# A change to a kernel

A Trainium2 kernel in Tile. Each change is traced through the code before it is run; then its result is given, and at the end why.

## The inputs

From the reference program:

~~~python
D_MODEL = 4096
BATCH = 1
SEQ = 256
DEPTH = 1
D_MIX = D_MODEL
D_GLA = D_MIX // 2
D_S5 = D_MIX - D_GLA
GLA_HEADS = 4
GLA_DK_TOTAL = D_GLA // 2
GLA_DK = GLA_DK_TOTAL // GLA_HEADS
GLA_DV = D_GLA // GLA_HEADS
GLA_GATE_RANK = 16
GLA_GATE_TAU = 16.0
GLA_CHUNK = 64
S5_GROUP = 16
S5_GROUPS = D_S5 // S5_GROUP
S5_STATE = 64
S5_DT_MIN = 1e-3
S5_DT_MAX = 1e-1
DEEPNORM_ALPHA = (2.0 * DEPTH) ** 0.25
DEEPNORM_BETA = (8.0 * DEPTH) ** -0.25
NORM_EPS = 1e-5
SPLIT_IDX = (
    GLA_DK_TOTAL,
    2 * GLA_DK_TOTAL,
    2 * GLA_DK_TOTAL + D_GLA,
    2 * GLA_DK_TOTAL + D_GLA + GLA_GATE_RANK,
    2 * GLA_DK_TOTAL + 2 * D_GLA + GLA_GATE_RANK,
    2 * GLA_DK_TOTAL + 2 * D_GLA + GLA_GATE_RANK + D_S5,
)
D_IN = 2 * GLA_DK_TOTAL + 2 * D_GLA + GLA_GATE_RANK + 2 * D_S5
kernel_name = 'hymba_gla_s5_deepnorm_adaln'
_first_inputs = setup_inputs
_narrow_inputs = setup_inputs
~~~

The reference program's inputs, by name, type and shape:

~~~text
x: float32 [1, 256, 4096]
c: float32 [1, 4096]
w_ada: float32 [1, 4096, 12288]
b_ada: float32 [1, 12288]
w_in: float32 [1, 4096, 10256]
w_gla_gate: float32 [1, 16, 1024]
b_gla_gate: float32 [1, 1024]
gla_norm_g: float32 [1, 512]
s5_lambda_re: float32 [1, 128, 64]
s5_lambda_im: float32 [1, 128, 64]
s5_log_dt: float32 [1, 128]
s5_b_re: float32 [1, 128, 64, 16]
s5_b_im: float32 [1, 128, 64, 16]
s5_c_re: float32 [1, 128, 16, 64]
s5_c_im: float32 [1, 128, 16, 64]
s5_d: float32 [1, 2048]
w_glu: float32 [1, 2048, 2048]
b_glu: float32 [1, 2048]
w_out: float32 [1, 4096, 4096]
ln_g: float32 [1, 4096]
ln_b: float32 [1, 4096]
~~~

## The kernel

This version passes the check below.

~~~python
import math
from contextlib import ExitStack, contextmanager
import numpy as np
import concourse.bass as bass
import concourse.tile as tile
from concourse import mybir
from concourse._compat import with_exitstack
F32 = mybir.dt.float32
F32R = mybir.dt.float32r
I32 = mybir.dt.int32
U32 = mybir.dt.uint32
AF = mybir.ActivationFunctionType
ALU = mybir.AluOpType
PSUM = bass.MemoryType.PSUM
P = 128
D = 4096
SEQ = 256
NH = 4
CH = 64
NCH = SEQ // CH
TAU = 16.0
DK_SCALE = 256 ** -0.5
DV = 512
EPS = 1e-5
ALPHA = 2.0 ** 0.25
NPAIR = 64
NB = 4
SPS, RAWS, HIS, LOS, T0 = 20, 6, 3, 3, 5
LATE, BG_LATE = 60, 100
ADA_LEAD = 1
RATES, PAUSE = (1.3, 0.92), 9
GATE_RATES = (1.2, 0.4, 1, 0.9, 0.6)
PAIRED = (6, 7, 7, 7, 7, 8, 7)
KINDS = (
    [c for i in range(4) for c in (("u", i), ("zs", i))]
    + [("qk", 0), ("va", 0), ("vb", 0), ("zg", 0)]
    + [c for h in range(1, 4) for c in (("qk", h), ("v", h), ("zg", h))]
)
WIDTHS = {"va": 256, "vb": 272}
FIRST_V = KINDS.index(("vb", 0))
S5_AT = KINDS.index(("qk", 0))
TAGS = {"rows": ("gr", 1), "x": ("s2", 4), "ta": ("s2", 4), "w1": ("s2", 4), "lam": ("s2", 4), "bc": ("s1", 2), "sc1": ("s0", 2), "sc2": ("s0", 2)}
COL0 = {"v": 2048, "zg": 4112, "u": 6160, "zs": 8208}
class Emit:
    def __init__(self, tc, ctx, io):
        self.tc, self.nc, self.io = tc, tc.nc, io
        pool = lambda name, bufs, **k: ctx.enter_context(tc.tile_pool(name=name, bufs=bufs, **k))
        self.cp = pool("cp", 1)
        self.sp = pool("sp", SPS)
        self.bp = pool("bp", 1)
        self.rp = pool("rp", RAWS)
        self.wp = pool("wp", HIS)
        self.tp = pool("tp", 1)
        self.dp = pool("dp", 1, space=bass.MemoryType.DRAM)
        self.mm = pool("mm", 2, space=PSUM)
        self.px = pool("px", 2, space=PSUM)
        self.pz = pool("pz", 2, space=PSUM)
        self.n = 0
    def nm(self, s):
        self.n += 1
        return f"{s}_{self.n}"
    def slot(self, shape, dt=F32, name="s"):
        return self.sp.tile(shape, dt, tag="s4", name=self.nm(name))
    def raw(self, shape, src):
        t = self.rp.tile(shape, F32, tag="raw", name=self.nm("raw"))
        self.nc.sync.dma_start(out=t, in_=src)
        return t
    def banks(self):
        return self.mm.tile([P, 2, 512], F32, tag="mm", name=self.nm("mm"))
    def xbank(self, shape=(P, 512)):
        return self.px.tile(list(shape), F32, tag="px", name=self.nm("px"))
    def zbank(self, shape=(P, 512)):
        return self.pz.tile(list(shape), F32, tag="pz", name=self.nm("pz"))
    def tmp(self, shape, tag):
        n = int(np.prod(shape[1:]))
        slot, bufs = TAGS.get(tag) or (("g2", 4) if n > 64 else ("t0", T0))
        return self.tp.tile(list(shape), F32, tag=slot, name=self.nm(tag), bufs=bufs)
    @contextmanager
    def later(self, n):
        self.tc.cur_priority = self.tc.cur_priority + n
        yield
        self.tc.cur_priority = self.tc.cur_priority - n
    def split(self, src):
        nc = self.nc
        hi = self.wp.tile(list(src.shape), F32R, tag="hi", name=self.nm("hi"))
        lo = self.wp.tile(list(src.shape), F32R, tag="lo", name=self.nm("lo"), bufs=LOS)
        nc.scalar.copy(out=hi, in_=src)
        nc.vector.tensor_tensor(out=lo, in0=src, in1=hi.bitcast(F32), op=ALU.subtract)
        return hi, lo
    def consts(self):
        nc, cp, io = self.nc, self.cp, self.io
        def load(name, shape, src):
            t = cp.tile(shape, F32, name=name)
            nc.sync.dma_start(out=t, in_=src)
            return t
        self.ct = load("ct", [P, 32], io["c_col"])
        self.silu_c = cp.tile([P, 32], F32, name="silu_c")
        nc.scalar.activation(out=self.silu_c, in_=self.ct, func=AF.Silu)
        self.ones = cp.tile([P, 1], F32, name="ones")
        nc.vector.memset(self.ones, 1.0)
        self.bada = load("bada", [P, 2, 32], io["b_ada_ss"])
        self.bglu = load("bglu", [P, 16], io["b_glu"])
        self.bgate = load("bgate", [P, 8], io["b_gla_gate"])
        self.ident = load("ident", [P, P], io["ident"])
        self.eye4 = load("eye4", [P, 32], io["eye4"])
        self.causal = load("causal", [P, P], io["causal"])
        self.smask = load("smask", [P, SEQ], io["smask"])
        self.dcol = load("dcol", [32, 64], io["s5_d"])
        self.gg = load("gg", [P, DV // P], io["gla_norm_g"])
    def ada_sums(self, piece):
        nc = self.nc
        self.rows = rows = self.tmp([P, 1024], "rows")
        for kt in range(32):
            t = self.raw([P, 1024], self.io["ada"][piece, kt])
            c = self.silu_c[:, kt : kt + 1]
            if kt == 0:
                nc.vector.tensor_scalar(out=rows, in0=t, scalar1=c, scalar2=None, op0=ALU.mult)
            else:
                nc.vector.scalar_tensor_tensor(out=rows, in0=t, scalar=c, in1=rows, op0=ALU.mult, op1=ALU.add)
            yield
    def ada_steps(self, unit):
        nc, io = self.nc, self.io
        xs = [self.tmp([P, 2, SEQ], "x") for _ in range(2)]
        for i in range(2):
            nc.gpsimd.dma_start(out=xs[i], in_=io["xT"][:, unit * 4 + 2 * i : unit * 4 + 2 * i + 2, :])
        yield from self.ada_sums(unit)
        ps = self.xbank([P, 2, 4, 64])[:, :, :, 0]
        for s in range(2):
            for kt in range(4):
                nc.tensor.matmul(ps[:, s, kt : kt + 1], lhsT=self.rows[:, 512 * s + kt * P : 512 * s + kt * P + P],
                                 rhs=self.ones[:, 0:1], start=True, stop=True)
        m1 = self.tmp([P, 2, 4], "m1")
        nc.vector.tensor_tensor(out=m1, in0=ps, in1=self.bada[:, :, unit * 4 : unit * 4 + 4], op=ALU.add)
        nc.vector.tensor_scalar(out=m1[:, 1], in0=m1[:, 1], scalar1=1.0, scalar2=None, op0=ALU.add)
        hi = self.slot([P, 4, SEQ], F32R, "hhi")
        lo = self.slot([P, 4, SEQ], F32R, "hlo")
        for kt in range(4):
            x = xs[kt // 2][:, kt % 2]
            nc.scalar.activation(out=x, in_=x, func=AF.Identity, scale=m1[:, 1, kt : kt + 1], bias=m1[:, 0, kt : kt + 1])
            nc.scalar.copy(out=hi[:, kt], in_=x)
            nc.vector.tensor_tensor(out=lo[:, kt], in0=x, in1=hi[:, kt].bitcast(F32), op=ALU.subtract)
        self.h[unit] = (hi, lo)
        yield
    def alloc_acc(self):
        acc = lambda name, n: [self.slot([P, 2, 512], name=name) for _ in range(n)]
        zsu = self.bp.tile([P, 8, 2, 512], F32, tag="b32", name="zsu")
        self.acc = {"qk": acc("qk", NH), "v": acc("v", NH), "zg": acc("zg", NH),
                    "zs": [zsu[:, i] for i in range(4)], "u": [zsu[:, 4 + i] for i in range(4)]}
        self.glr = self.cp.tile([P, 2, 16], F32, name="glr")
        self.glrt = self.cp.tile([16, SEQ], F32, name="glrt")
        self.zsd = self.dp.tile([P, 16, SEQ], F32, tag="zsd", name="zsd")
    def win_chunk(self, idx, units, first, last):
        nc, io = self.nc, self.io
        kind, i = KINDS[idx]
        w = WIDTHS.get(kind, 512)
        ps = self.banks()
        for n, unit in enumerate(units):
            hhi, hlo = self.h[unit]
            for half in range(2):
                src = io[f"w_{kind}"][2 * unit + half] if kind in WIDTHS else io["w_in"][idx - 2 * (idx > FIRST_V), 2 * unit + half]
                whi, wlo = self.split(self.raw([P, 2, w], src))
                todo = [(m, kt, t, r) for ts in (((hhi, whi), (hlo, whi)), ((hhi, wlo),)) for m in range(2) for kt in range(2) for t, r in ts]
                begun, left = set(), [t[0] for t in todo]
                for m, kt, t, r in todo:
                    left.remove(m)
                    st = n + half == 0 and m not in begun
                    en = n == len(units) - 1 and half == 1 and m not in left
                    begun.add(m)
                    nc.tensor.matmul(ps[:, m, 0:w], lhsT=t[:, 2 * half + kt, m * P : m * P + P], rhs=r[:, kt], start=st, stop=en)
        if kind == "va":
            parts = [(self.acc["v"][0][:, :, 0:256], ps[:, :, 0:256])]
        elif kind == "vb":
            parts = [(self.acc["v"][0][:, :, 256:512], ps[:, :, 0:256]), (self.glr, ps[:, :, 256:272])]
        else:
            parts = [(self.acc[kind][i], ps)]
        for d, p in parts:
            if first:
                nc.scalar.copy(out=d, in_=p)
            else:
                nc.vector.tensor_tensor(out=d, in0=p, in1=d, op=ALU.add)
        if not last:
            return
        dst = parts[0][0]
        if kind == "zg":
            nc.scalar.activation(out=dst, in_=dst, func=AF.Silu)
        if kind == "zs":
            for half in range(2):
                st = self.tmp([P, 2, SEQ], "zst")
                nc.scalar.activation(out=st, in_=self.turned(dst, 2 * half), func=AF.Silu)
                nc.gpsimd.dma_start(out=self.zsd[:, 4 * i + 2 * half : 4 * i + 2 * half + 2], in_=st)
        if kind == "u":
            self.s5_u4(i)
        if kind == "vb":
            tp = self.xbank()[0:16, 0:SEQ]
            for m in range(2):
                nc.tensor.transpose(out=tp[:, m * P : m * P + P], in_=self.glr[:, m], identity=self.ident)
            nc.scalar.copy(out=self.glrt, in_=tp)
    def turned(self, src, t0):
        tp = self.xbank([P, 2, SEQ])
        for t in range(2):
            for m in range(2):
                self.nc.tensor.transpose(out=tp[:, t, m * P : m * P + P], in_=src[:, m, (t0 + t) * P : (t0 + t + 1) * P], identity=self.ident)
        return tp
    def exp_exact(self, out, x, t):
        v = self.nc.vector
        C = 12582912.0
        xc, n, r, p, b = t
        v.tensor_scalar(out=xc, in0=x, scalar1=-170.0, scalar2=170.0, op0=ALU.max, op1=ALU.min)
        v.tensor_scalar(out=n, in0=xc, scalar1=math.log2(math.e), scalar2=C, op0=ALU.mult, op1=ALU.add)
        v.tensor_scalar(out=n, in0=n, scalar1=-C, scalar2=None, op0=ALU.add)
        v.scalar_tensor_tensor(out=r, in0=n, scalar=-0.693359375, in1=xc, op0=ALU.mult, op1=ALU.add)
        v.scalar_tensor_tensor(out=r, in0=n, scalar=2.12194440e-4, in1=r, op0=ALU.mult, op1=ALU.add)
        v.tensor_scalar(out=p, in0=r, scalar1=1.0 / 5040, scalar2=None, op0=ALU.mult)
        for k in (720, 120, 24, 6, 2, 1):
            v.scalar_tensor_tensor(out=p, in0=p, scalar=1.0 / k, in1=r, op0=ALU.add, op1=ALU.mult)
        v.tensor_scalar(out=p, in0=p, scalar1=1.0, scalar2=None, op0=ALU.add)
        for _ in range(2):
            v.tensor_scalar(out=xc, in0=n, scalar1=-126.0, scalar2=127.0, op0=ALU.max, op1=ALU.min)
            v.tensor_tensor(out=n, in0=n, in1=xc, op=ALU.subtract)
            v.tensor_scalar(out=xc, in0=xc, scalar1=127.0, scalar2=8388608.0, op0=ALU.add, op1=ALU.mult)
            v.tensor_copy(out=b, in_=xc)
            v.tensor_tensor(out=p, in0=p, in1=b.bitcast(F32), op=ALU.mult)
        v.tensor_copy(out=out, in_=p)
    def sincos(self, sin, cos, z, t):
        v = self.nc.vector
        C = 12582912.0
        k, r, r2, s, c, m, a, b = t
        v.tensor_scalar(out=k, in0=z, scalar1=2.0 / math.pi, scalar2=C, op0=ALU.mult, op1=ALU.add)
        v.tensor_scalar(out=k, in0=k, scalar1=-C, scalar2=None, op0=ALU.add)
        v.scalar_tensor_tensor(out=r, in0=k, scalar=-1.5703125, in1=z, op0=ALU.mult, op1=ALU.add)
        v.scalar_tensor_tensor(out=r, in0=k, scalar=-4.837512969970703125e-4, in1=r, op0=ALU.mult, op1=ALU.add)
        v.scalar_tensor_tensor(out=r, in0=k, scalar=-7.54978995489188216e-8, in1=r, op0=ALU.mult, op1=ALU.add)
        v.tensor_tensor(out=r2, in0=r, in1=r, op=ALU.mult)
        v.tensor_scalar(out=s, in0=r2, scalar1=-1.9515295891e-4, scalar2=8.3321608736e-3, op0=ALU.mult, op1=ALU.add)
        v.tensor_tensor(out=s, in0=s, in1=r2, op=ALU.mult)
        v.scalar_tensor_tensor(out=s, in0=s, scalar=-1.6666654611e-1, in1=r2, op0=ALU.add, op1=ALU.mult)
        v.tensor_tensor(out=s, in0=s, in1=r, op=ALU.mult)
        v.tensor_tensor(out=s, in0=s, in1=r, op=ALU.add)
        v.tensor_scalar(out=c, in0=r2, scalar1=2.443315711809948e-5, scalar2=-1.388731625493765e-3, op0=ALU.mult, op1=ALU.add)
        v.tensor_tensor(out=c, in0=c, in1=r2, op=ALU.mult)
        v.scalar_tensor_tensor(out=c, in0=c, scalar=4.166664568298827e-2, in1=r2, op0=ALU.add, op1=ALU.mult)
        v.scalar_tensor_tensor(out=c, in0=c, scalar=-0.5, in1=r2, op0=ALU.add, op1=ALU.mult)
        v.tensor_scalar(out=c, in0=c, scalar1=1.0, scalar2=None, op0=ALU.add)
        v.tensor_scalar(out=m, in0=k, scalar1=0.25, scalar2=C, op0=ALU.mult, op1=ALU.add)
        v.tensor_scalar(out=m, in0=m, scalar1=-C, scalar2=None, op0=ALU.add)
        v.scalar_tensor_tensor(out=m, in0=m, scalar=-4.0, in1=k, op0=ALU.mult, op1=ALU.add)
        v.tensor_tensor(out=a, in0=m, in1=m, op=ALU.mult)
        v.tensor_scalar(out=a, in0=a, scalar1=1.0, scalar2=None, op0=ALU.is_equal)
        v.tensor_scalar(out=b, in0=a, scalar1=-1.0, scalar2=1.0, op0=ALU.mult, op1=ALU.add)
        v.tensor_tensor(out=r, in0=a, in1=c, op=ALU.mult)
        v.tensor_tensor(out=r2, in0=b, in1=s, op=ALU.mult)
        v.tensor_tensor(out=r, in0=r, in1=r2, op=ALU.add)
        v.tensor_scalar(out=k, in0=m, scalar1=-0.5, scalar2=None, op0=ALU.is_lt)
        v.scalar_tensor_tensor(out=k, in0=m, scalar=1.5, in1=k, op0=ALU.is_gt, op1=ALU.add)
        v.tensor_scalar(out=k, in0=k, scalar1=-2.0, scalar2=1.0, op0=ALU.mult, op1=ALU.add)
        v.tensor_tensor(out=sin, in0=r, in1=k, op=ALU.mult)
        v.tensor_tensor(out=r, in0=a, in1=s, op=ALU.mult)
        v.tensor_tensor(out=r2, in0=b, in1=c, op=ALU.mult)
        v.tensor_tensor(out=r, in0=r, in1=r2, op=ALU.add)
        v.tensor_scalar(out=k, in0=m, scalar1=0.5, scalar2=None, op0=ALU.is_gt)
        v.scalar_tensor_tensor(out=k, in0=m, scalar=-1.5, in1=k, op0=ALU.is_lt, op1=ALU.add)
        v.tensor_scalar(out=k, in0=k, scalar1=-2.0, scalar2=1.0, op0=ALU.mult, op1=ALU.add)
        v.tensor_tensor(out=cos, in0=r, in1=k, op=ALU.mult)
    def cmul(self, out, a, b, t):
        v = self.nc.vector
        v.tensor_tensor(out=t, in0=a[:, 0:1].broadcast_to([P, 2, 64]), in1=b, op=ALU.mult)
        v.tensor_tensor(out=out, in0=a[:, 1:2].broadcast_to([P, 2, 64]), in1=b[:, ::-1], op=ALU.mult)
        v.tensor_tensor(out=out[:, 0], in0=t[:, 0], in1=out[:, 0], op=ALU.subtract)
        v.tensor_tensor(out=out[:, 1], in0=t[:, 1], in1=out[:, 1], op=ALU.add)
    def s5_params(self):
        nc, cp = self.nc, self.cp
        v = nc.vector
        lam = self.tmp([P, 3, 64], "lam")
        nc.gpsimd.dma_start(out=lam, in_=self.io["s5_lam"])
        sc = self.slot([P, 13, 64], name="s5scratch")
        ib = sc[:, 12].bitcast(I32)
        lr, li, ld = lam[:, 0], lam[:, 1], lam[:, 2]
        s = [sc[:, i] for i in range(12)]
        dt, zr, zi, mag = s[0], s[1], s[2], s[3]
        self.exp_exact(dt, ld, (s[4], s[5], s[6], s[7], ib))
        v.tensor_tensor(out=zr, in0=lr, in1=dt, op=ALU.mult)
        v.tensor_tensor(out=zi, in0=li, in1=dt, op=ALU.mult)
        self.exp_exact(mag, zr, (s[4], s[5], s[6], s[7], ib))
        self.pw = cp.tile([P, 3, 4, 64], F32, name="pw")
        self.af = cp.tile([P, 3, 4, 64], F32, name="af")
        self.a4 = cp.tile([P, 2, 2, 64], F32, name="a4")
        pw, af, a4 = self.pw, self.af, self.a4
        sn, cs = s[0], s[1]
        self.sincos(sn, cs, zi, s[4:12])
        a = sc[:, 10:12]
        v.tensor_tensor(out=a[:, 0], in0=mag, in1=cs, op=ALU.mult)
        v.tensor_tensor(out=a[:, 1], in0=mag, in1=sn, op=ALU.mult)
        den, nr, t, w = s[2], s[3], s[4], s[5]
        ni = a[:, 1]
        v.tensor_tensor(out=den, in0=lr, in1=lr, op=ALU.mult)
        v.tensor_tensor(out=t, in0=li, in1=li, op=ALU.mult)
        v.tensor_tensor(out=den, in0=den, in1=t, op=ALU.add)
        v.reciprocal(out=den, in_=den)
        v.tensor_scalar(out=nr, in0=a[:, 0], scalar1=-1.0, scalar2=None, op0=ALU.add)
        f = af[:, 0:2, 0]
        v.tensor_tensor(out=t, in0=nr, in1=lr, op=ALU.mult)
        v.tensor_tensor(out=w, in0=ni, in1=li, op=ALU.mult)
        v.tensor_tensor(out=t, in0=t, in1=w, op=ALU.add)
        v.tensor_tensor(out=f[:, 0], in0=t, in1=den, op=ALU.mult)
        v.tensor_tensor(out=t, in0=ni, in1=lr, op=ALU.mult)
        v.tensor_tensor(out=w, in0=nr, in1=li, op=ALU.mult)
        v.tensor_tensor(out=t, in0=t, in1=w, op=ALU.subtract)
        v.tensor_tensor(out=f[:, 1], in0=t, in1=den, op=ALU.mult)
        t2 = sc[:, 6:8]
        for k in range(1, 4):
            self.cmul(af[:, 0:2, k], a, af[:, 0:2, k - 1], t2)
        v.tensor_copy(out=pw[:, 1:3, 3], in_=a)
        for k in range(2, -1, -1):
            self.cmul(pw[:, 1:3, k], a, pw[:, 1:3, k + 1], t2)
        for o, i in ((pw[:, 0], pw[:, 2]), (af[:, 1], af[:, 1]), (af[:, 2], af[:, 0])):
            v.tensor_scalar(out=o, in0=i, scalar1=-1.0, scalar2=None, op0=ALU.mult)
        p4 = pw[:, 1:3, 0]
        for i in range(2):
            v.tensor_copy(out=a4[:, 0, i], in_=p4[:, 0])
        v.tensor_scalar(out=a4[:, 1, 0], in0=p4[:, 1], scalar1=-1.0, scalar2=None, op0=ALU.mult)
        v.tensor_copy(out=a4[:, 1, 1], in_=p4[:, 1])
        self.pad = [cp.tile([P, NB, 2, 4, 2, 16], F32, name=f"pad{i}") for i in range(2)]
        self.w0 = [cp.tile([P, NB, P], F32, name=f"w0_{i}") for i in range(2)]
        for t in self.pad + self.w0:
            nc.gpsimd.memset(t, 0.0)
    def pad_products(self, pad, src, co, m, on_act=False):
        nc = self.nc
        sh = [P, NB, 8, 16]
        ts = []
        for part, m in enumerate((m, 1 - m)):
            t = self.tmp(sh, "ta")
            c = co[:, m : m + 2].rearrange("p r k n -> p n (r k)").unsqueeze(3).broadcast_to(sh)
            nc.vector.tensor_tensor(out=t, in0=src[:, :, part, :].unsqueeze(2).broadcast_to(sh), in1=c, op=ALU.mult)
            ts.append(t.rearrange("p n r h -> p (n r) h"))
        if on_act:
            nc.vector.tensor_tensor(out=ts[0], in0=ts[0], in1=ts[1], op=ALU.add)
        for g in range(2):
            sl = slice(64 * g, 64 * g + 64)
            o = pad[sl, :, :, :, g, :].rearrange("p n r k h -> p (n r k) h")
            if on_act:
                nc.scalar.copy(out=o, in_=ts[0][sl])
            else:
                nc.vector.tensor_tensor(out=o, in0=ts[0][sl], in1=ts[1][sl], op=ALU.add)
    def s5_u4(self, i):
        nc = self.nc
        self.u4.append(self.slot([P, 16, 64], name="u4"))
        for half in range(2):
            uv = self.turned(self.acc["u"][i], 2 * half).rearrange("p t (c j) -> p t j c", j=4)
            for a in range(4):
                for j in range(4):
                    nc.scalar.copy(out=self.u4[i][32 * j : 32 * j + 32, 8 * half + a : 8 * half + 8 : 4, :], in_=uv[32 * a : 32 * a + 32, :, j, :])
    def s5_load(self, src):
        t = self.tmp([P, NB, src.shape[2], 16], "bc")
        self.nc.gpsimd.dma_start(out=t, in_=src)
        return t
    def s5_inputs(self):
        nc = self.nc
        flat = "p k g h -> p (k g h)"
        e = self.bp.tile([P, 162, 2, 32], F32, tag="b32", name="e")
        self.e, self.bcols = [e[:, 1:65], e[:, 98:162]], e[:, 65:97]
        nc.gpsimd.memset(e[:, 0:98:97], 0.0)
        self.moved = [e[:, 0:97], e[:, 65:161]]
        scans = [self.s5_scan(0), self.s5_scan(1)]
        self.scans = scans
        nb = NPAIR // NB
        def scan(b, n):
            with self.later(-LATE):
                drive(scans[0], n if b >= 8 else 0)
        loads = {b: self.s5_load(self.io["s5_b"][b]) for b in range(2)}
        prep = lambda b: self.pad_products(self.pad[b % 2], loads.pop(b), self.pw[:, :, :, b * NB : (b + 1) * NB], 1, True)
        prep(0)
        for b in range(nb):
            pad, w1s = self.pad[b % 2], []
            for n2 in range(NB // 2):
                tps = self.zbank([P, 2, 2, P])
                for m in range(2):
                    for ri in range(2):
                        nc.tensor.transpose(out=tps[:, m, ri], in_=pad[:, 2 * n2 + m, ri].rearrange(flat), identity=self.ident)
                w1s.append(self.tmp([P, 2, 2, P], "w1"))
                nc.scalar.copy(out=w1s[-1], in_=tps)
                if n2 == 0 and b + 1 < nb:
                    prep(b + 1)
                    if b + 2 < nb:
                        loads[b + 2] = self.s5_load(self.io["s5_b"][b + 2])
                scan(b, 3)
                yield
            eps = self.zbank([P, 2, 64, NB])
            for n in range(NB):
                pr = b * NB + n
                for ri in range(2):
                    nc.tensor.matmul(eps[:, ri, :, n], lhsT=w1s[n // 2][:, n % 2, ri], rhs=self.u4[pr // 16][:, pr % 16, :],
                                     start=True, stop=True)
            n0 = b * NB % 32
            nc.scalar.copy(out=self.e[b // 8][:, :, :, n0 : n0 + NB].rearrange("p c r n -> p r c n"), in_=eps)
            scan(b, 2)
            yield
    def s5_scan(self, h):
        v, e = self.nc.vector, self.e[h]
        a = self.a4[:, :, :, 32 * h : 32 * h + 32]
        for c in range(1, 64):
            t1 = self.tmp([P, 2, 32], "sc1")
            t2 = self.tmp([P, 2, 32], "sc2")
            v.tensor_tensor(out=t1, in0=a[:, 0], in1=e[:, c - 1], op=ALU.mult)
            v.tensor_tensor(out=t2, in0=a[:, 1], in1=e[:, c - 1, ::-1], op=ALU.mult)
            v.tensor_tensor(out=t1, in0=t1, in1=e[:, c], op=ALU.add)
            v.tensor_tensor(out=e[:, c], in0=t1, in1=t2, op=ALU.add)
            yield
    def s5_prep(self, b):
        if b % 8 == 0:
            self.nc.gpsimd.dma_start(out=self.bcols, in_=self.io["s5_bd"][b // 8])
        ct = self.s5_load(self.io["s5_c"][b]) if self.ct_next is None else self.ct_next
        self.ct_next = self.s5_load(self.io["s5_c"][b + 1]) if b + 1 < NPAIR // NB else None
        self.pad_products(self.pad[b % 2], ct, self.af[:, :, :, b * NB : (b + 1) * NB], 0)
        sh = [32, NB, 32]
        self.nc.vector.tensor_tensor(out=self.dd[b % 2][0:32], in0=self.eye4[0:32].unsqueeze(1).broadcast_to(sh),
                                     in1=self.dcol[:, b * NB : (b + 1) * NB].unsqueeze(2).broadcast_to(sh), op=ALU.mult)
    def s5_states(self, b):
        nc = self.nc
        pad = self.pad[b % 2]
        moved = self.moved[b // 8]
        y0, l0 = ((0, 65), (32, 0))[b // 8]
        yps = self.zbank([P, NB, P])
        for n in range(NB):
            for ri in range(2):
                nc.tensor.matmul(yps[:, n, 0 : moved.shape[1]], lhsT=pad[:, n, ri].rearrange("p k g h -> p (k g h)"),
                                 rhs=moved[:, :, ri, (b * NB + n) % 32], start=ri == 0, stop=ri == 1)
        kt = self.tmp([P, NB, 32], "kt")
        nc.vector.tensor_tensor(out=kt, in0=yps[:, :, l0 : l0 + 32], in1=self.dd[b % 2], op=ALU.add)
        ys = self.tmp([P, NB, 64], "ys")
        nc.scalar.copy(out=ys, in_=yps[:, :, y0 : y0 + 64])
        return kt, ys
    def s5_lags(self, b, kt):
        nc = self.nc
        w0 = self.w0[b % 2]
        kps = self.xbank()[:, 0:P]
        nc.tensor.transpose(out=kps, in_=kt.rearrange("p n h -> p (n h)"), identity=self.ident)
        for n in range(NB):
            for j in range(4):
                nc.scalar.copy(out=w0[32 * j : 32 * j + 32, n, 32 * j : P], in_=kps[32 * n : 32 * n + 32, 0 : P - 32 * j])
    def s5_outputs(self):
        nc = self.nc
        nb = NPAIR // NB
        self.y = []
        self.ct_next = None
        self.dd = [self.cp.tile([P, NB, 32], F32, name=f"dd{i}") for i in range(2)]
        for t in self.dd:
            nc.gpsimd.memset(t, 0.0)
        self.s5_prep(0)
        yield
        nxt = None
        for b in range(-1, nb):
            ys = nxt
            if b == 7:
                for _ in range(PAUSE):
                    yield
            with self.later(-BG_LATE):
                drive(self.scans[1], 6)
            if b + 1 < nb:
                kt, nxt = self.s5_states(b + 1)
            if b + 2 < nb:
                self.s5_prep(b + 2)
            yield
            with self.later(-BG_LATE):
                drive(self.scans[1], 6)
            if b >= 0:
                o = self.zbank([P, NB, 64])
                for n in range(NB):
                    pr = b * NB + n
                    nc.tensor.matmul(o[:, n], lhsT=self.w0[b % 2][:, n], rhs=self.u4[pr // 16][:, pr % 16, :], start=True, stop=True)
                nc.vector.tensor_tensor(out=o, in0=o, in1=ys, op=ALU.add)
                if b % 4 == 0:
                    self.y.append(self.slot([P, 4, SEQ], name="y"))
                yv = self.y[-1][:, b % 4].rearrange("p (j c) -> p j c", j=4)
                for a in range(NB):
                    for j in range(4):
                        nc.scalar.activation(out=yv[32 * a : 32 * a + 32, j], in_=o[32 * j : 32 * j + 32, a], func=AF.Gelu_apprx_tanh)
                yield
            if b + 1 < nb:
                self.s5_lags(b + 1, kt)
                yield
    def glu_prepare(self):
        nc = self.nc
        yhl = self.bp.tile([P, 4, 2, 4, SEQ], F32R, tag="b32", name="yhl")
        self.yh = [yhl[:, q, 0] for q in range(4)]
        self.yl = [yhl[:, q, 1] for q in range(4)]
        for q in range(4):
            nc.scalar.copy(out=self.yh[q], in_=self.y[q])
            nc.vector.tensor_tensor(out=self.yl[q], in0=self.y[q], in1=self.yh[q].bitcast(F32), op=ALU.subtract)
    def glu_chunk(self, cc):
        nc, io = self.nc, self.io
        q, t0 = cc // 2, 2 * (cc % 2)
        ps = self.banks()[:, 0].rearrange("p (m t) -> p m t", m=2)
        if cc % 2 == 0:
            zs = self.slot([P, 4, SEQ], name="zsq")
            nc.gpsimd.dma_start(out=zs, in_=self.zsd[:, 4 * q : 4 * q + 4])
            yq = self.y[q].rearrange("p t (j c) -> p t j c", j=4)
            nc.vector.tensor_tensor(out=yq, in0=yq, in1=zs.rearrange("p t (c j) -> p t j c", j=4), op=ALU.mult)
        for u in range(4):
            raw = self.raw([P, 4, 256], io["w_glu"][cc, u])
            whi, wlo = self.split(raw)
            todo = [(m, kt, w, t) for ts in (((whi, self.yh[u]), (whi, self.yl[u])), ((wlo, self.yh[u]),))
                    for m in range(2) for kt in range(4) for w, t in ts]
            for j, (m, kt, w, t) in enumerate(todo):
                nc.tensor.matmul(ps[:, m], lhsT=w[:, kt, m * P : m * P + P], rhs=t[:, kt, :],
                                 start=u == 0 and j == 0, stop=u == 3 and j == len(todo) - 1)
            yield
        sg = self.tmp([P, 2, SEQ], "sg")
        for m in range(2):
            nc.scalar.activation(out=sg[:, m], in_=ps[:, m], func=AF.Sigmoid, bias=self.bglu[:, 2 * cc + m : 2 * cc + m + 1])
        nc.vector.tensor_tensor(out=sg, in0=self.y[q][:, t0 : t0 + 2], in1=sg, op=ALU.mult)
        if cc % 2 == 0:
            self.oh[4 + q] = self.slot([P, 4, SEQ], F32R, "ohi")
            self.ol[4 + q] = self.slot([P, 4, SEQ], F32R, "olo")
        hi, lo = (t[4 + q][:, t0 : t0 + 2].rearrange("p t (c j) -> p t j c", j=4) for t in (self.oh, self.ol))
        sg = sg.rearrange("p t (j c) -> p t j c", j=4)
        nc.scalar.copy(out=hi, in_=sg)
        nc.vector.tensor_tensor(out=lo, in0=sg, in1=hi.bitcast(F32), op=ALU.subtract)
    def gla_head(self, h):
        nc = self.nc
        v = nc.vector
        qk = self.acc["qk"][h]
        q, k = (qk[:, t].rearrange("p (t n) -> p t n", t=2) for t in range(2))
        ps = self.xbank([P, 2, SEQ])
        wg = self.tmp([16, 2, P], "wg")
        nc.gpsimd.dma_start(out=wg, in_=self.io["w_gla_gate"][:, h])
        for t in range(2):
            nc.tensor.matmul(ps[:, t], lhsT=wg[:, t], rhs=self.glrt, start=True, stop=True)
        x = self.tmp([P, 2, SEQ], "gx")
        for t in range(2):
            nc.scalar.activation(out=x[:, t], in_=ps[:, t], func=AF.Identity, bias=self.bgate[:, 2 * h + t : 2 * h + t + 1])
        l = self.tmp([P, 2, SEQ], "gl")
        nc.scalar.activation(out=l, in_=x, func=AF.Abs)
        nc.scalar.activation(out=l, in_=l, func=AF.Exp, scale=-1.0)
        nc.scalar.activation(out=l, in_=l, func=AF.Ln, bias=self.ones[:, 0:1])
        v.scalar_tensor_tensor(out=x, in0=x, scalar=0.0, in1=l, op0=ALU.min, op1=ALU.subtract)
        for t in range(2):
            v.tensor_tensor_scan(out=l[:, t], data0=self.smask, data1=x[:, t], initial=0.0, op0=ALU.mult, op1=ALU.add)
        ds_ = self.tmp([P, 2, NCH, NCH], "ds")
        nc.gpsimd.memset(ds_, 0.0)
        lv = l.rearrange("p t (c n) -> p t c n", n=CH)
        for c in range(1, NCH):
            v.tensor_tensor(out=ds_[:, :, c, 0:c], in0=ds_[:, :, c - 1, 0:c],
                            in1=lv[:, :, c - 1, CH - 1 : CH].broadcast_to([P, 2, c]), op=ALU.add)
        nc.scalar.activation(out=ds_, in_=ds_, func=AF.Exp, scale=1.0 / TAU)
        nc.scalar.activation(out=x, in_=l, func=AF.Exp, scale=1.0 / TAU)
        tq, tk = (self.turned(qk, t) for t in (0, 2))
        v.scalar_tensor_tensor(out=q, in0=tq, scalar=DK_SCALE, in1=x, op0=ALU.mult, op1=ALU.mult)
        nc.scalar.activation(out=x, in_=l, func=AF.Exp, scale=-1.0 / TAU)
        v.tensor_tensor(out=k, in0=tk, in1=x, op=ALU.mult)
        ap = self.xbank([P, 3, P])
        kv = k.rearrange("p t (c n) -> p t c n", n=CH)
        for c in range(NCH):
            njt = 1 if c < 2 else 2
            if c == 0:
                kd = k
            else:
                kd = self.tmp([P, 2, 2 * njt, CH], f"kd{njt}")
                v.tensor_tensor(out=kd, in0=kv[:, :, 0 : 2 * njt],
                                in1=ds_[:, :, c, 0 : 2 * njt].unsqueeze(3).broadcast_to([P, 2, 2 * njt, CH]), op=ALU.mult)
                kd = kd.rearrange("p t c n -> p t (c n)")
            for jt in range(njt):
                o = ap[:, jt + c // 2, CH * (c % 2) : CH * (c % 2) + CH]
                for t in range(2):
                    nc.tensor.matmul(o, lhsT=kd[:, t, jt * P : jt * P + P], rhs=q[:, t, c * CH : c * CH + CH],
                                     start=t == 0, stop=t == 1)
        att = self.tmp([P, 3, P], "att")
        nc.gpsimd.memset(att, 0.0)
        v.tensor_copy(out=att[:, 1], in_=ap[:, 1])
        for i in (0, 2):
            v.copy_predicated(att[:, i], self.causal.bitcast(U32), ap[:, i])
        yield
        zg = self.acc["zg"][h]
        ss = self.tmp([P, 2], "ss")
        ops = []
        for it in range(2):
            ps = self.xbank()
            for jt in range(it + 1):
                nc.tensor.matmul(ps, lhsT=att[:, jt + it], rhs=self.acc["v"][h][:, jt], start=jt == 0, stop=jt == it)
            sq = self.tmp([P, DV], "sq")
            nc.scalar.activation(out=sq, in_=ps, func=AF.Square, accum_out=ss[:, it : it + 1])
            ops.append(ps)
        rs = self.rsqrt(ss, 1.0 / DV, 2)
        for it in range(2):
            v.scalar_tensor_tensor(out=zg[:, it], in0=ops[it], scalar=rs[:, it : it + 1], in1=zg[:, it],
                                   op0=ALU.mult, op1=ALU.mult)
        yield
        o = zg
        hi = self.slot([P, 4, SEQ], F32R, "ohi")
        lo = self.slot([P, 4, SEQ], F32R, "olo")
        for it in range(2):
            tp = self.xbank([P, 4, P])
            for t in range(4):
                nc.tensor.transpose(out=tp[:, t], in_=o[:, it, t * P : t * P + P], identity=self.ident)
            for t in range(4):
                ht, g = hi[:, t, it * P : it * P + P], self.gg[:, t : t + 1]
                nc.scalar.activation(out=ht, in_=tp[:, t], func=AF.Copy, scale=g)
                v.scalar_tensor_tensor(out=lo[:, t, it * P : it * P + P], in0=tp[:, t], scalar=g, in1=ht.bitcast(F32),
                                       op0=ALU.mult, op1=ALU.subtract)
        self.oh[h], self.ol[h] = hi, lo
    def rsqrt(self, x, scale, n):
        v = self.nc.vector
        a = self.tmp([P, n], "rsa")
        y = self.tmp([P, n], "rsy")
        t = self.tmp([P, n], "rst")
        v.tensor_scalar(out=a, in0=x, scalar1=scale, scalar2=EPS, op0=ALU.mult, op1=ALU.add)
        v.tensor_copy(out=t, in_=a.bitcast(I32))
        v.tensor_scalar(out=t, in0=t, scalar1=-0.5, scalar2=1597463007.0, op0=ALU.mult, op1=ALU.add)
        v.tensor_copy(out=y.bitcast(I32), in_=t)
        for _ in range(3):
            v.scalar_tensor_tensor(out=t, in0=y, scalar=-0.5, in1=y, op0=ALU.mult, op1=ALU.mult)
            v.tensor_tensor(out=t, in0=t, in1=a, op=ALU.mult)
            v.scalar_tensor_tensor(out=y, in0=t, scalar=1.5, in1=y, op0=ALU.add, op1=ALU.mult)
        return y
    def gate_steps(self):
        nc, io = self.nc, self.io
        self.gates = []
        for qd in range(4):
            yield from self.ada_sums(8 + qd)
            gate = self.dp.tile([1, 1024], F32, tag=f"gate{qd}", name=f"gate{qd}")
            for j in range(2):
                b = self.tmp([1, 512], "gb")
                nc.gpsimd.dma_start(out=b, in_=io["b_ada_g"][:, qd * 1024 + j * 512 : qd * 1024 + j * 512 + 512])
                ps = self.xbank()
                nc.tensor.matmul(ps[0:1], lhsT=self.ones[:, 0:1], rhs=self.rows[:, 512 * j : 512 * j + 512], start=True, stop=True)
                nc.vector.tensor_tensor(out=b, in0=ps[0:1], in1=b, op=ALU.add)
                nc.gpsimd.dma_start(out=gate[:, 512 * j : 512 * j + 512], in_=b)
            self.gates.append(gate)
    def wout(self, cc, half):
        nc, io = self.nc, self.io
        ps = self.banks()
        for n4 in range(4):
            hi, lo = self.oh[4 * half + n4], self.ol[4 * half + n4]
            for n2 in range(2):
                raw = self.raw([P, 2, 512], io["w_out"][cc, half * 8 + n4 * 2 + n2])
                whi, wlo = self.split(raw)
                todo = [(m, it, t, w) for ts in (((hi, whi), (lo, whi)), ((hi, wlo),)) for m in range(2) for it in range(2) for t, w in ts]
                first, last = n4 + n2 == 0, n4 + n2 == 4
                for j, (m, it, t, w) in enumerate(todo):
                    nc.tensor.matmul(ps[:, it], lhsT=t[:, 2 * n2 + m, it * P : it * P + P], rhs=w[:, m],
                                     start=first and j in (0, 2), stop=last and j >= len(todo) - 2)
                yield
        if half == 0:
            self.part[cc] = self.slot([P, 2, 512], name="part")
            nc.scalar.copy(out=self.part[cc], in_=ps)
        else:
            nc.vector.tensor_tensor(out=self.part[cc], in0=ps, in1=self.part[cc], op=ALU.add)
        yield
    def residual(self, cc):
        nc, io = self.nc, self.io
        v = nc.vector
        r = self.part[cc]
        x = self.slot([P, 2, 512], name="xo")
        nc.gpsimd.dma_start(out=x, in_=io["x_tok"][cc])
        g = self.tmp([P, 1, 512], "lng")
        nc.gpsimd.dma_start(out=g[:, 0], in_=io["ln_g"][cc * 512 : cc * 512 + 512].partition_broadcast(P))
        gate = self.tmp([P, 1, 512], "gate")
        nc.gpsimd.dma_start(out=gate[:, 0], in_=self.gates[cc // 2][0, 512 * (cc % 2) : 512 * (cc % 2) + 512].partition_broadcast(P))
        v.tensor_tensor(out=r, in0=r, in1=gate.broadcast_to([P, 2, 512]), op=ALU.mult)
        v.scalar_tensor_tensor(out=r, in0=x, scalar=ALPHA, in1=r, op0=ALU.mult, op1=ALU.add)
        for it in range(2):
            v.bn_stats(out=self.stats[:, it, cc], in_=r[:, it])
        return lambda: v.tensor_tensor(out=r, in0=r, in1=g.broadcast_to([P, 2, 512]), op=ALU.mult)
    def ln_rows(self):
        nc = self.nc
        x = self.tmp([P, 2, 32], "lnx")
        nc.gpsimd.dma_start(out=x, in_=self.io["ln_gb"])
        hi, lo = (self.wp.tile([P, 2, 32], F32R, tag=t, name=f"ln{t}", bufs=None if t == "hi" else LOS) for t in ("hi", "lo"))
        nc.scalar.copy(out=hi, in_=x)
        nc.vector.tensor_tensor(out=lo, in0=x, in1=hi.bitcast(F32), op=ALU.subtract)
        self.lnd = self.dp.tile([5, D], F32R, tag="lnd", name="lnd")
        for i, (t, j) in enumerate(((hi, 0), (hi, 0), (lo, 0), (hi, 1), (lo, 1))):
            nc.gpsimd.dma_start(out=self.lnd[i].rearrange("(p n) -> p n", p=P), in_=t[:, j])
    def layer_norm(self, rest):
        nc, io = self.nc, self.io
        v = nc.vector
        gb = self.bp.tile([5, 8, 512], F32R, tag="b32", name="gbr")
        nc.gpsimd.dma_start(out=gb, in_=self.lnd.rearrange("r (c n) -> r c n", n=512))
        cols = self.tmp([P, 2, 5], "ncols")
        nc.gpsimd.memset(cols, 1.0)
        mv = self.tmp([P, 2, 2], "mv")
        for it in range(2):
            v.bn_aggr(out=mv[:, it], in_=self.stats[:, it].rearrange("p c s -> p (c s)"))
        rs = self.rsqrt(mv[:, :, 1], 1.0, 2)
        nm = self.tmp([P, 2], "nm")
        v.scalar_tensor_tensor(out=nm, in0=mv[:, :, 0], scalar=-1.0, in1=rs, op0=ALU.mult, op1=ALU.mult)
        nh = self.tmp([P, 2], "nh")
        v.tensor_copy(out=nh.bitcast(F32R), in_=nm)
        for j in (0, 2):
            v.tensor_copy(out=cols[:, :, j], in_=nh)
        v.tensor_tensor(out=cols[:, :, 1], in0=nm, in1=nh, op=ALU.subtract)
        tp = self.xbank()[0:5, 0 : 2 * P].rearrange("r (i p) -> r i p", i=2)
        for it in range(2):
            nc.tensor.transpose(out=tp[:, it], in_=cols[:, it], identity=self.ident)
        nt = self.wp.tile([5, 2, P], F32R, tag="hi", name="nt")
        nc.scalar.copy(out=nt, in_=tp)
        rest()
        for cc in range(8):
            r = self.part[cc]
            ps = self.banks()
            for it in range(2):
                nc.tensor.matmul(ps[:, it], lhsT=nt[:, it], rhs=gb[:, cc], start=True, stop=True)
                v.scalar_tensor_tensor(out=r[:, it], in0=r[:, it], scalar=rs[:, it : it + 1], in1=ps[:, it], op0=ALU.mult, op1=ALU.add)
            nc.sync.dma_start(out=io["out"][:, cc * 512 : cc * 512 + 512].rearrange("(i p) n -> p i n", p=P), in_=r)
def drive(g, n=1):
    for _ in range(n):
        if next(g, "end") == "end":
            return False
    return True
class Stages:
    def __init__(self, *stages):
        self.stages, self.due = list(stages), 0.0
    def step(self, rate=None):
        if self.stages:
            g, r = self.stages[0]
            self.due += r if rate is None else rate
            n = int(self.due)
            self.due -= n
            if not drive(g, n):
                self.stages.pop(0)
                self.due = 0.0
    def finish(self):
        for g, _ in self.stages:
            drive(g, 999)
        self.stages = []
def chain(*gs):
    for g in gs:
        yield from g
def win_plan():
    nch = len(KINDS)
    paired = [[]]
    for b in range(1, 8):
        n = PAIRED[b - 1]
        paired.append(list(range(nch - n, nch) if b % 2 == 1 else range(n)))
    paired.append([])
    plan = []
    for b in range(8):
        pairs = [(n, [b - 1, b]) for n in paired[b]]
        alone = [(n, [b]) for n in range(nch) if n not in paired[b] + paired[b + 1]]
        plan.append(alone + pairs if b == 7 else pairs + alone)
    return plan
@with_exitstack
def hymba_layer(ctx: ExitStack, tc: tile.TileContext, io):
    em = Emit(tc, ctx, io)
    em.h = {}
    em.part = {}
    em.consts()
    em.alloc_acc()
    em.stats = em.cp.tile([P, 2, 8, 6], F32, name="stats")
    em.oh, em.ol = [None] * 8, [None] * 8
    drive(em.ada_steps(0), 99)
    with em.later(LATE):
        em.s5_params()
        em.ln_rows()
    em.u4 = []
    s5 = Stages((em.s5_inputs(), RATES[0]), (em.s5_outputs(), RATES[1]))
    nch = len(KINDS)
    ada = chain(*[em.ada_steps(u) for u in range(1, 8)])
    plan = win_plan()
    marks, at = [], 0
    for b, visits in enumerate(plan):
        marks.append(at)
        at += sum(len(us) for _, us in visits)
    marks[0], pos, done = 0, 0, 0
    gt = Stages((em.gate_steps(), 1))
    turn = []
    for b, visits in enumerate(plan):
        for n, us in visits:
            last = us[-1] == 7
            em.win_chunk(n, us, us[0] == 0, last)
            pos += len(us)
            want = round(33 * np.interp(pos + ADA_LEAD, marks, range(8)))
            drive(ada, want - done)
            done = max(done, want)
            kind, i = KINDS[n]
            steps = range(len(us) if kind in WIDTHS else 2 * len(us))
            if b == 7:
                for _ in steps:
                    gt.step(GATE_RATES[0] if n < S5_AT else GATE_RATES[1])
            if last and n >= S5_AT:
                with em.later(LATE):
                    for _ in steps:
                        s5.step()
                if turn:
                    drive(turn.pop(), 9)
                if kind == "vb" or kind == "qk" and i:
                    head = em.gla_head(i if kind == "qk" else 0)
                    drive(head)
                if kind == "zg":
                    drive(head)
                    turn.append(head)
    for cc in range(8):
        for i, _ in enumerate(em.wout(cc, 0)):
            if i < 8:
                with em.later(BG_LATE):
                    s5.step()
                gt.step(GATE_RATES[2] if cc > 2 else 0)
                if cc == 0 and i == 3:
                    drive(turn.pop(), 9)
    s5.finish()
    em.glu_prepare()
    for cc in range(8):
        for _ in em.glu_chunk(cc):
            gt.step(GATE_RATES[3])
    left = []
    for cc in range(8):
        for i, _ in enumerate(em.wout(cc, 1)):
            gt.step(GATE_RATES[4])
            if i == 4 and left and len(em.gates) > left[0] // 2:
                em.residual(left.pop(0))()
        left.append(cc)
    gt.finish()
    for cc in left[:-1]:
        em.residual(cc)()
    em.layer_norm(em.residual(left[-1]))
def _layout(inputs):
    a = {k: np.asarray(v) for k, v in inputs.items()}
    f = np.ascontiguousarray
    d = {}
    x = a["x"][0]
    d["xT"] = f(x.T.reshape(32, P, SEQ).transpose(1, 0, 2))
    d["x_tok"] = f(x.reshape(2, P, 8, 512).transpose(2, 1, 0, 3))
    d["c_col"] = f(a["c"].reshape(32, P).T)
    w = a["w_ada"][0]
    ss = w[:, : 2 * D].reshape(32, P, 2, 8, 512).transpose(3, 0, 1, 2, 4).reshape(8, 32, P, 1024)
    gate = w[:, 2 * D :].reshape(32, P, 4, 1024).transpose(2, 0, 1, 3)
    d["ada"] = np.concatenate([ss, gate])
    d["b_ada_ss"] = f(a["b_ada"][0, : 2 * D].reshape(2, 32, P).transpose(2, 0, 1))
    d["b_ada_g"] = f(a["b_ada"][:, 2 * D :])
    w = a["w_in"][0]
    pieces = lambda c0, n: w[:, c0 : c0 + n].reshape(16, 2, P, n).transpose(0, 2, 1, 3)
    chunk = lambda kind, i: (np.concatenate([pieces(256 * i, 256), pieces(1024 + 256 * i, 256)], 3) if kind == "qk"
                             else pieces(COL0[kind] + 512 * i, 512))
    d["w_in"] = f(np.stack([chunk(kind, i) for kind, i in KINDS if kind not in WIDTHS]))
    d["w_va"], d["w_vb"] = f(pieces(2048, 256)), np.concatenate([pieces(2304, 256), pieces(4096, 16)], 3)
    d["w_gla_gate"] = f(a["w_gla_gate"][0].reshape(16, NH, 2, P))
    d["b_gla_gate"] = f(a["b_gla_gate"][0].reshape(8, P).T)
    d["gla_norm_g"] = f(a["gla_norm_g"][0].reshape(DV // P, P).T)
    pairs = lambda t: t.reshape(NPAIR, 2, 64).transpose(1, 2, 0).reshape(P, NPAIR)
    ldt = np.broadcast_to(a["s5_log_dt"][0][:, None], (128, 64))
    d["s5_lam"] = f(np.stack([pairs(a["s5_lambda_re"][0]), pairs(a["s5_lambda_im"][0]), pairs(ldt)], 1))
    bl = lambda t: t.reshape(NPAIR, 2, 64, 16).transpose(1, 2, 0, 3).reshape(P, NPAIR, 16)
    cl = lambda t: t.reshape(NPAIR, 2, 16, 64).transpose(1, 3, 0, 2).reshape(P, NPAIR, 16)
    cut = lambda re, im: np.stack([re, im], 2).reshape(P, NPAIR // NB, NB, 2, 16).transpose(1, 0, 2, 3, 4)
    b, c = cut(bl(a["s5_b_re"][0]), bl(a["s5_b_im"][0])), cut(cl(a["s5_c_re"][0]), cl(a["s5_c_im"][0]))
    bd = np.zeros((2, P, 2, 16, 2, 32), np.float32)
    flat = np.stack([bl(a["s5_b_re"][0]), bl(a["s5_b_im"][0])], 3).reshape(P, 2, 32, 16, 2).transpose(1, 0, 3, 4, 2)
    for g in range(2):
        bd[:, 64 * g : 64 * g + 64, g] = flat[:, 64 * g : 64 * g + 64]
    d["s5_b"], d["s5_c"], d["s5_bd"] = f(b), f(c), bd.reshape(2, P, 32, 2, 32)
    d["s5_d"] = f(a["s5_d"][0].reshape(64, 32).T)
    d["w_glu"] = f(a["w_glu"][0].reshape(4, 4, P, 8, 256).transpose(3, 0, 2, 1, 4))
    d["b_glu"] = f(a["b_glu"][0].reshape(16, P).T)
    d["w_out"] = f(a["w_out"][0].reshape(16, 2, P, 8, 512).transpose(3, 0, 2, 1, 4))
    d["ln_g"] = f(a["ln_g"][0])
    d["ln_gb"] = f(np.stack([a["ln_g"].reshape(P, 32), a["ln_b"].reshape(P, 32)], 1))
    d["ident"] = np.eye(P, dtype=np.float32)
    d["eye4"] = np.tile(np.eye(32, dtype=np.float32), (4, 1))
    d["causal"] = np.triu(np.ones((P, P), np.float32))
    sm = np.ones((P, SEQ), np.float32)
    sm[:, ::CH] = 0.0
    d["smask"] = sm
    return d
def kernel(**inputs):
    import concourse.bacc as _bacc
    from concourse.bass_utils import run_bass_kernel_spmd as _run
    d = _layout(inputs)
    nc = _bacc.Bacc("TRN2", target_bir_lowering=False, num_devices=1, dynamic_dma_scratch_size=8192)
    io = {}
    for name, t in d.items():
        io[name] = nc.dram_tensor(f"in_{name}", t.shape, mybir.dt.from_np(t.dtype), kind="ExternalInput").ap()
    io["out"] = nc.dram_tensor("out_0", (SEQ, D), F32, kind="ExternalOutput").ap()
    with tile.TileContext(nc, schedule_with_timeline_sim=True) as tc:
        hymba_layer(tc, io)
    r = _run(nc, [{f"in_{k}": t for k, t in d.items()}], core_ids=[0])
    return r.results[0]["out_0"].reshape(1, SEQ, D)
~~~

## The check

Each version is built for the chip and then run in the instruction-level simulator with its race detector on. The run must end, and the outputs must be finite and agree with the reference within bounds. A version can fail by a data race, a semaphore race, a deadlock, NaN or inf, wrong values, a read of memory that it has not written, or a refusal by the build. The simulator fills memory that was never written with NaN and refuses most reads of bytes that still belong to an earlier tile. Tile gives a tile its slot at its first write; tiles of one tag take their slots in the order in which the code first writes them, while other ready work may be reordered; a deadlock over slots is found when the kernel is built. The race detector takes semaphore waits and drains, with what follows from them, as order. Queue order serves between TensorE's matmuls and transposes, except in the row-tile case below; on another engine it does not order a compute instruction's write after an earlier compute instruction's read, whatever the distance. It also counts as data races, when nothing orders them, two engines on one PSUM bank and 32-partition quadrant, reads included; two matmuls from different row tiles of one tiling mode into one bank and quadrant; and two Pool instructions in which different Q7 cores both read or both write the same 16 partitions, the cores being counted from each operand's start partition. A wait on an engine's compute instruction covers its earlier compute instructions. Most reads of SBUF or PSUM bytes last written under another tensor's name are refused, padding included.

## Change 1, to the kernel above

~~~diff
--- before.py
+++ after.py
@@ -25,10 +25,10 @@
 ALPHA = 2.0 ** 0.25
 NPAIR = 64
 NB = 4
-SPS, RAWS, HIS, LOS, T0 = 20, 6, 3, 3, 5
+SPS, RAWS, HIS, LOS, T0 = 20, 6, 3, 3, 3
 LATE, BG_LATE = 60, 100
 ADA_LEAD = 1
-RATES, PAUSE = (1.3, 0.92), 9
+RATES = (1.3, 2.4, 1.4)
 GATE_RATES = (1.2, 0.4, 1, 0.9, 0.6)
 PAIRED = (6, 7, 7, 7, 7, 8, 7)
 KINDS = (
@@ -360,12 +360,8 @@
         self.e, self.bcols = [e[:, 1:65], e[:, 98:162]], e[:, 65:97]
         nc.gpsimd.memset(e[:, 0:98:97], 0.0)
         self.moved = [e[:, 0:97], e[:, 65:161]]
-        scans = [self.s5_scan(0), self.s5_scan(1)]
-        self.scans = scans
+        self.scan = e.rearrange("p c r n -> p c (r n)")
         nb = NPAIR // NB
-        def scan(b, n):
-            with self.later(-LATE):
-                drive(scans[0], n if b >= 8 else 0)
         loads = {b: self.s5_load(self.io["s5_b"][b]) for b in range(2)}
         prep = lambda b: self.pad_products(self.pad[b % 2], loads.pop(b), self.pw[:, :, :, b * NB : (b + 1) * NB], 1, True)
         prep(0)
@@ -382,7 +378,6 @@
                     prep(b + 1)
                     if b + 2 < nb:
                         loads[b + 2] = self.s5_load(self.io["s5_b"][b + 2])
-                scan(b, 3)
                 yield
             eps = self.zbank([P, 2, 64, NB])
             for n in range(NB):
@@ -392,18 +387,18 @@
                                      start=True, stop=True)
             n0 = b * NB % 32
             nc.scalar.copy(out=self.e[b // 8][:, :, :, n0 : n0 + NB].rearrange("p c r n -> p r c n"), in_=eps)
-            scan(b, 2)
             yield
-    def s5_scan(self, h):
-        v, e = self.nc.vector, self.e[h]
-        a = self.a4[:, :, :, 32 * h : 32 * h + 32]
+    def s5_scan(self):
+        v, a4 = self.nc.vector, self.a4
+        at = lambda c: self.scan[:, c + 1 : c + 99 : 97].rearrange("p h (r n) -> p h r n", r=2)
+        a = [a4[:, i].rearrange("p r (h n) -> p h r n", h=2) for i in range(2)]
         for c in range(1, 64):
-            t1 = self.tmp([P, 2, 32], "sc1")
-            t2 = self.tmp([P, 2, 32], "sc2")
-            v.tensor_tensor(out=t1, in0=a[:, 0], in1=e[:, c - 1], op=ALU.mult)
-            v.tensor_tensor(out=t2, in0=a[:, 1], in1=e[:, c - 1, ::-1], op=ALU.mult)
-            v.tensor_tensor(out=t1, in0=t1, in1=e[:, c], op=ALU.add)
-            v.tensor_tensor(out=e[:, c], in0=t1, in1=t2, op=ALU.add)
+            t1 = self.tmp([P, 2, 2, 32], "sc1")
+            t2 = self.tmp([P, 2, 2, 32], "sc2")
+            v.tensor_tensor(out=t1, in0=a[0], in1=at(c - 1), op=ALU.mult)
+            v.tensor_tensor(out=t2, in0=a[1], in1=at(c - 1)[:, :, ::-1], op=ALU.mult)
+            v.tensor_tensor(out=t1, in0=t1, in1=at(c), op=ALU.add)
+            v.tensor_tensor(out=at(c), in0=t1, in1=t2, op=ALU.add)
             yield
     def s5_prep(self, b):
         if b % 8 == 0:
@@ -450,18 +445,11 @@
         nxt = None
         for b in range(-1, nb):
             ys = nxt
-            if b == 7:
-                for _ in range(PAUSE):
-                    yield
-            with self.later(-BG_LATE):
-                drive(self.scans[1], 6)
             if b + 1 < nb:
                 kt, nxt = self.s5_states(b + 1)
             if b + 2 < nb:
                 self.s5_prep(b + 2)
             yield
-            with self.later(-BG_LATE):
-                drive(self.scans[1], 6)
             if b >= 0:
                 o = self.zbank([P, NB, 64])
                 for n in range(NB):
@@ -752,7 +740,7 @@
         em.s5_params()
         em.ln_rows()
     em.u4 = []
-    s5 = Stages((em.s5_inputs(), RATES[0]), (em.s5_outputs(), RATES[1]))
+    s5 = Stages((em.s5_inputs(), RATES[0]), (em.s5_scan(), RATES[1]), (em.s5_outputs(), RATES[2]))
     nch = len(KINDS)
     ada = chain(*[em.ada_steps(u) for u in range(1, 8)])
     plan = win_plan()
@@ -791,7 +779,7 @@
     for cc in range(8):
         for i, _ in enumerate(em.wout(cc, 0)):
             if i < 8:
-                with em.later(BG_LATE):
+                with em.later(BG_LATE if len(s5.stages) == 1 else 0):
                     s5.step()
                 gt.step(GATE_RATES[2] if cc > 2 else 0)
                 if cc == 0 and i == 3:
~~~

### Trace

1. The diff, hunk by hunk.
- Constants: `T0` goes from 5 to 3, which is the `bufs` of tag `t0`. `RATES` becomes `(1.3, 2.4, 1.4)` and `PAUSE` goes.
- `s5_inputs`: the two scan generators and the helper `scan(b, n)` go. `self.scan` appears as a view `[P, 162, 64]` of `e`.
- Two `scan(b, ...)` calls go from the loop.
- `s5_scan`: one generator does both halves. `sc1` and `sc2` become `[P, 2, 2, 32]` in tag `s0`. The operands are `at(c)` and `a[i]`.
- `s5_outputs`: the `PAUSE` yields and two `drive(self.scans[1], 6)` blocks go.
- `hymba_layer`: a third stage is added, and the priority shift in the first `wout` loop becomes conditional.

2. Do the scan indices hit the right columns? `e` has 162 columns: 0 and 97 are zeroed by `nc.gpsimd.memset(e[:, 0:98:97], 0.0)`, 1 to 64 are half 0, 65 to 96 are `bcols`, and 98 to 161 are half 1. `at(c)` takes `c + 1 : c + 99 : 97`, which gives c+1 and c+98.
- Trip c=1 reads at(0), columns 1 and 98, and updates columns 2 and 99.
- Trip c=32 reads columns 32 and 129 and updates 33 and 130.
- Trip c=63 reads 63 and 160 and updates 64 and 161, with slice end 162, equal to the extent.

Nothing reaches `bcols` or the zero columns, so the indices are right.

3. Are the coefficients aligned with them? `a4[:, i]` is `[P, 2, 64]`, and `p r (h n) -> p h r n` with h=2 gives steps 32, 64, 1. The old slice was `32 * h : 32 * h + 32` for each part, the same elements. `at(c - 1)[:, :, ::-1]` reverses dim r of `[P, h, r, n]`, as the old `e[:, c - 1, ::-1]` did. All operands are SBUF fp32 on the Vector engine, starting at partition 0, with three free dims. The two inputs start in one quadrant, so the cross-quadrant hang named in the Trainium skill's VectorE page has no instance here.

4. Who writes those bytes first? The copies `self.e[b // 8][:, :, :, n0 : n0 + NB]` cover 8 blocks of 4 columns in each half for all 64 values of c. The scan is now the second stage, popped in only after `s5_inputs` has ended, so all sixteen copies come earlier in code. `s5_outputs` comes third, after all 63 trips have been written. Its reads through `self.moved` therefore follow the finished scan in program order, and Tile draws the dependence between engines. `self.scans` and `PAUSE` have no remaining user in the printed lines.

5. Space. `s0` has 2 slots, growing from 64·4 = 256 bytes to 128·4 = 512, so +512 bytes. `t0` loses 2 slots, each of at most 64·4 = 256 bytes (`lnx` is the largest, n = 64), so −512. The net is zero. This explains why `T0` was cut, but raises the question whether three slots suffice.

6. Who uses `t0`? `tmp` takes it for any tag outside `TAGS` with n ≤ 64: `m1` (8), `lnx` (64), `ds` (32), `ss` (2), `rsa`, `rsy`, `rst` (2 each), `mv` (4), `ncols` (10), `nm` and `nh` (2 each). Early users: `m1` is alone in an ada step, at first. `lnx` is read by two instructions and then dies.

7. `gla_head`. `ds` is written by memset and read up to the last `kd`. It may overlap nothing of `rsqrt` except by reordering, and it depends on nothing that waits for a later `t0` tile. Then `ss` gets the `Square` sums, and `rsqrt` first writes `rsa` from `ss`. After that read `ss` is dead. `rst` is next, then `rsy`. Peak: `rsa`, `rst`, `rsy`, which is three. An `m1` from a later ada step comes after in the order or is already allocated and completes by itself. Three slots are enough here, though exactly.

8. `layer_norm`. First writes in code order:
- `nc.gpsimd.memset(cols, 1.0)` takes slot 1.
- `v.bn_aggr(out=mv[:, it], ...)` takes slot 2.
- Inside `self.rsqrt(mv[:, :, 1], 1.0, 2)`, `v.tensor_scalar(out=a, in0=x, ...)` takes slot 3.
- `v.tensor_copy(out=t, in_=a.bitcast(I32))` is the first write of `rst` and needs a fourth slot.

9. Can any of the three be free by then?
- `cols` is still to be written by `v.tensor_copy(out=cols[:, :, j], in_=nh)` and read by `nc.tensor.transpose(out=tp[:, it], in_=cols[:, it], ...)`. Both need `nh`, which needs `nm`, which needs `rs`, the result of `rsqrt`.
- `mv` is read again by `v.scalar_tensor_tensor(out=nm, in0=mv[:, :, 0], scalar=-1.0, in1=rs, ...)`, also after `rsqrt`.
- `rsa` is read by this very copy and then by `v.tensor_tensor(out=t, in0=t, in1=a, op=ALU.mult)` in each Newton trip, which needs `rst`.

Each holder waits on a chain that passes through the first write of `rst`, and that write waits on a holder. The cycle is closed.

10. Could reordering avoid it? Tiles of one tag are first written in code order, so `cols` cannot be put after `rst`, and `mv` and `rsa` are data inputs anyway. Earlier `t0` tiles only take slots away. With five slots the same run holds `cols`, `mv`, `rsa`, `rst`, `rsy`: exactly five. After `rsqrt`, `rsa` and `rst` free two slots for `nm` and `nh`. So the old constant was the minimum and 3 falls short by two.

11. Remaining places. `later(BG_LATE if len(s5.stages) == 1 else 0)` alters priority only, and enters and leaves with the same n. `s0` needs `t1` and `t2`: two slots, and each trip releases both at its fourth instruction, so the rotation goes on. `s5.finish()` drives each remaining stage up to 999 steps, enough for the 63 scan trips and the outputs.

12. Weighing. The scan rewrite appears sound in indices, order and operands. The cut of `T0` leaves `layer_norm` with four live tiles at the first write of `rst` and three slots, on every schedule. The forecast is a slot deadlock, found when the kernel is built, before any value is computed.

Verdict before the run: it deadlocks (chance of passing: 3 in 100).

### Result

The version deadlocked.

~~~text
DeadlockException: Deadlock detected!
Tile rst_2674_14133 (needed by I-14135, InstTensorCopy from kernel.py::594) is waiting for a slot of tag 't0' of pool 'tp' (bufs=3); all of that tag's slots are held by mv_2671_14128, ncols_2670_14126, rsa_2672_14131.
If the tiles on a line above must be live at the same time, raise bufs= for their tag or give some of them another tag.
  line 860, in kernel: with tile.TileContext(nc, schedule_with_timeline_sim=True) as tc:
~~~

## Trying a fix

Step 8 of the trace found it, and step 9 the cycle: `rst_2674_14133`, first written by I-14135, needs a fourth `t0` slot, while `bufs=3` is filled by `ncols_2670_14126`, `mv_2671_14128` and `rsa_2672_14131`. The two outer tiles need slots outside `t0`.

~~~diff
--- before.py
+++ after.py
@@ -40,5 +40,6 @@
 FIRST_V = KINDS.index(("vb", 0))
 S5_AT = KINDS.index(("qk", 0))
-TAGS = {"rows": ("gr", 1), "x": ("s2", 4), "ta": ("s2", 4), "w1": ("s2", 4), "lam": ("s2", 4), "bc": ("s1", 2), "sc1": ("s0", 2), "sc2": ("s0", 2)}
+TAGS = {"rows": ("gr", 1), "x": ("s2", 4), "ta": ("s2", 4), "w1": ("s2", 4), "lam": ("s2", 4), "bc": ("s1", 2), "sc1": ("s0", 2), "sc2": ("s0", 2),
+        "ncols": ("s0", 2), "mv": ("s0", 2)}
 COL0 = {"v": 2048, "zg": 4112, "u": 6160, "zs": 8208}
 class Emit:
~~~

`ncols` and `mv` take the two `s0` slots, idle once the scan has ended, and fit their 512 bytes. `t0` then holds `rsa`, `rst`, `rsy`, and later `rsy`, `nm`, `nh`: three each time. Space stays as in the change. The `s4` count peaks at 20 in the first `wout` loop: eight `ohi`/`olo`, seven `part`, five `u4` and `y`. A value fault in the rewritten scan, hidden so far, is the remaining risk. Chance of passing: 91 in 100.

The patched version passed the check.

The pass confirms that three `t0` slots serve once `ncols` and `mv` sit in `s0`; the patched version was not run on a chip. The patch cures the fault for the check, keeps `T0` at 3 and takes no more space. It gives up none of the change, but `layer_norm` now also rests on `s0` being free of `sc1` and `sc2` by then. The `s4` count was not tested on its own.

## Why change 1 failed

The rule that decides the case is one slot per live tile, with the first writes of a tag in code order. It comes from the check's text. Before the change five `t0` slots covered the peak in `layer_norm`, the first write of `rsy`, with none to spare; the tiles that `layer_norm` holds across `rsqrt` had no other tag.

On a chip. The build stops while the instructions are being ordered, so no program exists and nothing reaches a chip.

The trace in hindsight. Steps 8 and 9 decided it and hold: they foretold the holders and the waiting tile that the message names. Step 5's "This explains why `T0` was cut" is a guess at a motive. Step 10's minimum of five holds only while `ncols` and `mv` share `t0` with the tiles of `rsqrt`; with those two in `s0`, three were enough. The deadlock alone said nothing of the rewritten scan of steps 2 to 4. The patched version keeps that scan, so its pass settles the doubt there as far as the check goes. It also keeps `T0` at 3, so it bears out step 7's count for `gla_head`.

To carry over. When a change lowers the `bufs` of a tag that several helpers share, list for each caller the tiles live at every first write, counting those the caller holds across a helper such as `rsqrt`, and compare the largest count with the new number.
